# A hybrid attention, retention, state-space and pooling layer with an MLP

A Trainium2 kernel in raw Bass, and a series of changes to it. Each change is traced through the code, then its result is given.

The kernel runs a 256-token, 2048-wide layer: an input projection, four mixing branches with gates, an output projection, an MLP and a final gated step. Weights stream from HBM through a four-slot ring `raw`. The scalar engine copies each tile into a high part `whi`, the vector engine subtracts to form the low part `wlo`, and the tensor engine accumulates three products per tile into one of two PSUM buffers `acc`. Transposes and the branch computations use the two PSUM buffers `aux`, interleaved with gate tiles by `until(...)`. Counting semaphores such as `raw_in`, `hi_done`, `lo_done`, `tile_used` and `grp_free` order the engines.

## The inputs

The reference program's inputs, by name, type and shape:

~~~text
x: float32 [1, 256, 2048]
p: float32 [1, 1, 256, 256]
g_mix: float32 [1, 2048]
w_in: float32 [1, 2048, 12568]
w_cmp_k: float32 [1, 32, 64, 64]
w_cmp_v: float32 [1, 32, 64, 64]
s5_a_re: float32 [1, 32, 64]
s5_a_im: float32 [1, 32, 64]
s5_log_dt: float32 [1, 32]
s5_b_re: float32 [1, 32, 64, 16]
s5_b_im: float32 [1, 32, 64, 16]
s5_c_re: float32 [1, 32, 16, 64]
s5_c_im: float32 [1, 32, 16, 64]
s5_d: float32 [1, 512]
s5_w_glu: float32 [1, 512, 1024]
pool_w: float32 [1, 4, 128, 128]
pool_scale: float32 [1, 512]
w_branch: float32 [1, 4, 512, 2048]
w_out: float32 [1, 2048, 2048]
g_mlp: float32 [1, 2048]
w_mlp_up: float32 [1, 2048, 8192]
w_mlp_down: float32 [1, 8192, 2048]
w_ple_gate: float32 [1, 2048, 2048]
w_ple_proj: float32 [1, 256, 2048]
g_final: float32 [2048]
~~~

## The kernel

This version passes the check below. Parts that the changes do not touch are left out, as marked.

~~~python
import math
from contextlib import ExitStack
import numpy as np
import concourse.bass as bass
from concourse import mybir
F32 = mybir.dt.float32
F32R = mybir.dt.float32r
ALU = mybir.AluOpType
ACT = mybir.ActivationFunctionType
AX_X = mybir.AxisListType.X
P = 128
D = 2048
S = 256
TT = S // P
KT = D // P
CW = 512
TK = 2
NCH = D // CW
TPU = KT // TK
BW = D // 4
NH, NG, DH = 8, 2, 64
R = NH // NG
NCMP = (S - 32) // 16 + 1
CP = 32
RH, RD = 4, 128
SG, SN, SC = 32, 64, 16
ST = SG * SN // P
TH = P
EPS = 1e-6
NEG = -1e30
FF = 4 * D
NFG = FF // D
PD = 256
# ... lines 34 to 42 left out
ZS = RG0 + BW
NZ = -(-ZS // CW)
ZLAST = ZS - (NZ - 1) * CW
U_MG = NZ
U_GP = U_MG + 4 * NCH
U_BR = U_GP + 1
U_WO = U_BR + NCH
U_FF = U_WO + NCH
U_PG = U_FF + NFG * 2 * NCH
U_END = U_PG + NCH
TILES = U_END * TPU
T_MG = U_MG * TPU
G_MG = NZ
G_GP = G_MG + 4 * NCH
G_BR = G_GP + 2 + NCH
G_WO = G_BR + 4 * NCH
G_FF = G_WO + NCH
G_PG = G_FF + NFG * 2 * NCH
TP_RET, TP_GLU, TP_M = 0, 1, 2
TP_H = TP_M + NCH
TP_FF = TP_H + NCH
TP_P = TP_FF + NFG * NCH
X_LOADS = [(0, TPU - 1), (1, 1)]
X_SQUARES = [(0, TPU - 1), (1, 2)]
X_SCALED = 4
RING = 4
AHEAD = RING - 1
WARM = 4
LOADED = 7
A_BAND, A_POOL, A_SEL, A_QTR, A_KTR, A_CS, A_PCT = 2, 4, 6, 7, 8, 9, 13
A_HEAD = [14 + 4 * i for i in range(NH)]
A_RTR = A_HEAD[-1] + 5
A_RS = [A_RTR + 2 + i for i in range(RH)]
A_U5 = A_RS[-1] + 1
A_RQUAD = A_U5 + 2
A_S5 = [A_RQUAD + 2 + 7 * n + (11 if n >= 4 else 0) for n in range(8)]
A_END = 4 * NCH * TPU
def hybrid_layer(nc, a, out):
    ctx = ExitStack()
    with ctx:
        offset = [-(-nc.sbuf_base // 32) * 32]
        names = [0]
        def at(off, shape, dt=F32):
            names[0] += 1
            return nc.alloc_sbuf_tensor_at(f"sb{names[0]}", [P, *shape], dt, offset=off).ap()
        def size(shape):
            return 4 * int(np.prod(shape))
        class Region:
            def __init__(self, off, nbytes):
                self.off, self.end = off, off + nbytes
            def __call__(self, *shape, dt=F32):
                off, self.off = self.off, -(-(self.off + size(shape)) // 32) * 32
                assert self.off <= self.end, (self.off, self.end)
                return at(off, shape, dt)
        def region(nbytes):
            off = offset[0]
            offset[0] += nbytes
            return off, nbytes
        KB = 1024
# ... lines 102 to 204 left out
        psum = [ctx.enter_context(nc.psum_tensor(f"ps{i}", [P, 2 * CW], F32)) for i in range(4)]
        acc = psum[:2]
        aux = psum[2:]
        def sem(name):
            return ctx.enter_context(nc.semaphore(name))
        raw_in = [sem(f"raw_in{i}") for i in range(RING)]
        hi_done = sem("hi_done")
        lo_done = sem("lo_done")
        tile_used = sem("tile_used")
        grp_free = sem("grp_free")
        tp_in = sem("tp_in")
        tp_hi = sem("tp_hi")
        tp_lo = sem("tp_lo")
        x_in = [sem(f"x_in{i}") for i in range(TT)]
        xt_in = [sem(f"xt_in{i}") for i in range(TPU)]
        g_in = sem("g_in")
        zeros_done = sem("zeros_done")
        x_lo = sem("x_lo")
        x_hi = sem("x_hi")
        p_in = sem("p_in")
        const_in = sem("const_in")
        pool_in = sem("pool_in")
        cmp_in = sem("cmp_in")
        mask_in = sem("mask_in")
        ret_in = sem("ret_in")
        h_in = sem("h_in")
        fin_in = sem("fin_in")
        s5_in = sem("s5_in")
        s5_b_in = [sem(f"s5_b_in{i}") for i in range(2)]
        rot_in = sem("rot_in")
# ... lines 235 to 258 left out
        C = CW
        def cols(w, r0, c0, width=C):
            rows = slice(r0, r0 + TK * P) if isinstance(r0, int) else bass.ds(r0, TK * P)
            cs = slice(c0, c0 + width) if isinstance(c0, int) else bass.ds(c0, width)
            return w[rows, cs].rearrange("(k p) n -> p k n", p=P)
        def load_tile(sp, u, j, src, width=C):
            if not isinstance(u, int) or u * TPU + j >= RING:
                sp.wait_ge(lo_done, u * TPU + (j - RING + 1))
            s = j % RING
            sp.dma_start(raw[:, s, :].rearrange("p (k n) -> p k n", k=TK)[:, :, 0:width], src)\
                .then_inc(raw_in[s], 16)
        def split_hi(act, u, j):
            if isinstance(u, int) and u * TPU + j >= TILES:
                return
            act.wait_ge(raw_in[j % RING], u * (16 * TPU // RING) + 16 * (j // RING + 1))
            if not isinstance(u, int) or u * TPU + j >= RING:
                act.wait_ge(tile_used, u * TPU + (j - RING + 1))
            act.activation(whi[:, j % RING, :], raw[:, j % RING, :], ACT.Copy).then_inc(hi_done, 1)
        def split_lo(eng, u, j):
            if isinstance(u, int) and u * TPU + j >= TILES:
                return
            eng.wait_ge(hi_done, u * TPU + (j + 1))
            eng.tensor_tensor(wlo[:, j % RING, :], raw[:, j % RING, :], whi[:, j % RING, :].bitcast(F32),
                              ALU.subtract).then_inc(lo_done, 1)
        def products(pe, u, j, g, par, x_hi, x_lo, kt, first, last, width=C):
            if first:
                if not isinstance(g, int) or g >= 2:
                    pe.wait_ge(grp_free, 2 * g - 2)
            pe.wait_ge(lo_done, u * TPU + (j + 1))
            s = j % RING
            for k in range(TK):
                w_h = whi[:, s, k * C:k * C + width]
                w_l = wlo[:, s, k * C:k * C + width]
                for tt in range(TT):
                    o = acc[par][:, tt * C:tt * C + width]
                    xh = x_hi[:, kt + k, tt * P:(tt + 1) * P]
                    xl = x_lo[:, kt + k, tt * P:(tt + 1) * P]
                    pe.matmul(o, xh, w_h, start=first and k == 0, stop=False)
                    pe.matmul(o, xh, w_l, start=False, stop=False)
                    mm = pe.matmul(o, xl, w_h, start=False, stop=last and k == TK - 1)
            mm.then_inc(tile_used, 1)
        def group_ready(eng, u, j):
            eng.wait_ge(tile_used, u * TPU + (j + 1))
        def quad_in(pe, n, par, src):
            if not isinstance(n, int) or n >= 2:
                pe.wait_ge(tp_lo, n - 1)
            for k in range(4):
                for tt in range(TT):
                    mm = pe.transpose(aux[par][:, k * S + tt * P:k * S + (tt + 1) * P], src(k, tt), ident[:, :])
            mm.then_inc(tp_in, 1)
        def quad_hi(act, n, par, dst, scale=None):
            act.wait_ge(tp_in, n + 1)
            if scale is None:
                act.activation(dst.rearrange("p k t -> p (k t)"), aux[par][:, :], ACT.Copy).then_inc(tp_hi, 1)
                return
            for k in range(4):
                i = act.activation(dst[:, k, :], aux[par][:, k * S:(k + 1) * S], ACT.Copy, scale=scale[:, k:k + 1])
            i.then_inc(tp_hi, 1)
        def quad_lo(v, n, par, dst, hi, scale=None):
            v.wait_ge(tp_hi, n + 1)
            if scale is None:
                v.tensor_tensor(dst.rearrange("p k t -> p (k t)"), aux[par][:, :],
                                hi.rearrange("p k t -> p (k t)").bitcast(F32), ALU.subtract).then_inc(tp_lo, 1)
                return
            for k in range(4):
                i = v.scalar_tensor_tensor(out=dst[:, k, :], in0=aux[par][:, k * S:(k + 1) * S],
                                           scalar=scale[:, k:k + 1], in1=hi[:, k, :].bitcast(F32),
                                           op0=ALU.mult, op1=ALU.subtract)
            i.then_inc(tp_lo, 1)
        def features(x, tt, k):
            return x[:, tt, k * P:(k + 1) * P]
        def interleaved(step):
            at_tile = [0]
            def until(n):
                while at_tile[0] < min(n, A_END):
                    step(at_tile[0])
                    at_tile[0] += 1
            return until
        gate_mem = nc.dram_tensor("gate_mem", (4 * NCH, P, TT * CW), F32, kind="Internal").ap()
        block = ctx.enter_context(nc.Block())
        @block.sync
        def _(sp):
            sp.dma_start(g_mix[:, :], a["g_mix"]).then_inc(g_in, 16)
            for i in range(NZ):
                width = C if i < NZ - 1 else ZLAST
                for j in range(TPU):
                    if i == 0:
                        sp.dma_start(xt[:, TK * j:TK * (j + 1), :], cols(a["xt"], j * TK * P, 0, S))\
                            .then_inc(xt_in[j], 16)
                    load_tile(sp, i, j, cols(a["w_mix"], j * TK * P, i * C, width), width)
                    if (i, j) in X_LOADS:
                        tt = X_LOADS.index((i, j))
                        sp.dma_start(xin[:, tt, :], a["x"][tt * P:(tt + 1) * P, :]).then_inc(x_in[tt], 16)
                if i == 1:
                    sp.dma_start(s5p[:, :, :], a["s5p"]).then_inc(const_in, 16)
                    sp.dma_start(ident[:, :], a["ident"]).then_inc(const_in, 16)
                    sp.dma_start(g_mlp[:, :], a["g_mlp"]).then_inc(const_in, 16)
                    sp.dma_start(s5_d[:, :], a["s5_d"]).then_inc(const_in, 16)
                    sp.dma_start(p_raw[:, :, :], a["pt"].rearrange("(k p) t -> p k t", p=P)).then_inc(p_in, 16)
                if i == 3:
                    sp.wait_ge(x_lo, TPU)
                    sp.wait_ge(ssq_done, TT)
                    sp.dma_start(w_cmp[:, :, :], a["w_cmp"]).then_inc(cmp_in, 16)
# ... lines 362 to 367 left out
            def gate_tile(t):
                i, j = t // TPU, t % TPU
                load_tile(sp, U_MG + i, j, cols(a["w_in"], j * TK * P, ZS + (i % 4) * D + (i // 4) * C))
                if j == LOADED and i:
                    gate_store(i - 1)
            def gate_store(i):
                sp.wait_ge(grp_free, 2 * (G_MG + i + 1))
                sp.dma_start(gate_mem[i], gstage[:, i % 2, :]).then_inc(gate_out[i % 2], 16)
# ... lines 376 to 379 left out
            sp.dma_start(cmask[:, :, :, :], a["cmask"]).then_inc(mask_in, 16)
            sp.dma_start(tri[:, :], a["tri"]).then_inc(mask_in, 16)
            sp.dma_start(rot[:, :, :, :], a["rot"]).then_inc(rot_in, 16)
            sp.dma_start(s5_b[0][:, :, :, :], a["s5_b"][0]).then_inc(s5_b_in[0], 16)
# ... lines 384 to 402 left out
            def gate_load(n, b):
                sp.dma_start(gates[:, b, :], gate_mem[4 * n + b]).then_inc(gate_in[b], 16)
# ... lines 405 to 431 left out
            for n in range(NCH):
                for j in range(TPU):
                    load_tile(sp, U_PG + n, j, cols(a["w_pg"], j * TK * P, n * C))
            for n in range(NCH):
                for tt in range(TT):
                    sp.wait_ge((out_dve, out_act)[tt], n + 1)
                    sp.dma_start(out[tt * P:(tt + 1) * P, n * C:(n + 1) * C], h[:, tt, n * C:(n + 1) * C])\
                        .then_inc(out_sem, 16)
            sp.wait_ge(out_sem, 16 * TT * NCH)
        @block.tensor
        def _(pe):
            pe.wait_ge(zeros_done, 1)
            for _ in range(WARM):
                pe.matmul(aux[0][:, 0:C], z[:, 0, 0:P], z[:, 0, 0:C], start=True, stop=True)
            for i in range(NZ):
                width = C if i < NZ - 1 else ZLAST
                for j in range(TPU):
                    if i == 0:
                        pe.wait_ge(x_lo, j + 1)
                    products(pe, i, j, i, i % 2, u_hi, u_lo, j * TK, j == 0, j == TPU - 1, width)
            def hidden_in(k):
                pe.wait_ge(grp_free, 2 * (G_WO + k + 1))
                quad_in(pe, TP_H + k, (TP_H + k) % 2, lambda kk, tt: features(h, tt, 4 * k + kk))
            def last_in(k):
                pe.wait_ge(grp_free, 2 * (G_PG - NCH + k + 1))
                quad_in(pe, TP_P + k, (TP_P + k) % 2, lambda kk, tt: features(h, tt, 4 * k + kk))
            def gate_tile(t):
                i, j = t // TPU, t % TPU
                products(pe, U_MG + i, j, G_MG + i, (G_MG + i) % 2, u_hi, u_lo, j * TK, j == 0, j == TPU - 1)
            until = interleaved(gate_tile)
            until(A_BAND)
            pe.wait_ge(grp_free, 2 * NZ)
# ... lines 464 to 499 left out
            def q_pairs(c0, o):
                for tt in range(TT):
                    mm = pe.transpose(o[:, tt * P:(tt + 1) * P], z[:, tt, c0:c0 + P], ident[:, :])
                return mm
            def q_block(hd, half):
                return hd // 2 if half == hd % 2 else NH // 2 + (hd + 1) // 2
            until(A_QTR)
# ... lines 507 to 515 left out
            mm.then_inc(sg["k_tr"], 1)
            pe.wait_ge(sg["xg_sb"], 1)
            q_pairs(Q0 + 4 * P - DH, aux[1][:, S:2 * S])
            pe.wait_ge(sg["q_sb"], 1)
            for k in range(4):
                mm = q_pairs(Q0 + k * P - DH, aux[0][:, k * S:(k + 1) * S])
            mm.then_inc(sg["q_tr"], 1)
            def cmp_scores(rr):
                for g in range(NG):
                    for tt in range(TT):
                        o = tt * C + (g * R + rr) * CP
                        mm = pe.matmul(aux[1][:, o:o + CP],
                                       q_t[tt * DH:(tt + 1) * DH, q_block(2 * rr + g, tt), tt * P:(tt + 1) * P],
                                       kc_t[tt * DH:(tt + 1) * DH, g, :], start=True, stop=True)
                return mm
            def scores(hd):
                if hd >= 1:
                    pe.wait_ge(sg["sc_exp"], 4 * hd)
                for tt in (1, 0):
                    n = (tt + 1) * P
                    for i in range(2):
                        o = i * C + (0 if tt else S)
                        mm = pe.matmul(aux[0][:, o:o + n],
                                       q_t[i * DH:(i + 1) * DH, q_block(hd, i), tt * P:(tt + 1) * P],
                                       k_t[i * DH:(i + 1) * DH, hd % 2, 0:n], start=True, stop=True)
                mm.then_inc(sg["sc_done"], 1)
            until(A_CS)
            pe.wait_ge(sg["k_sb"], 1)
            pe.wait_ge(sg["q_sb"], 2)
            cmp_scores(0)
            cmp_scores(1)
            until(A_CS + 1)
            cmp_scores(2)
            cmp_scores(3).then_inc(sg["cs_done"], 1)
            scores(0)
            until(A_PCT)
            pe.wait_ge(sg["pc_done"], 1)
            for g in range(NG):
                for tt in range(TT):
                    o = (g * TT + tt) * P
# ... lines 556 to 604 left out
            def ret_scores(hd):
                if hd >= 2:
                    pe.wait_ge(sg["rs_dec"], hd - 1)
                b = (hd % 2) * C
                pe.matmul(aux[0][:, b:b + S], rk_t[:, hd, 0:P], rq_t[:, hd, :], start=True, stop=True)
                pe.matmul(aux[0][:, b + S:b + 3 * P], rk_t[:, hd, P:S], rq_t[:, hd, P:S],
                          start=True, stop=True).then_inc(sg["rs_done"], 1)
# ... lines 612 to 615 left out
            for hd in range(RH):
# ... lines 617 to 626 left out
                pe.matmul(aux[1][:, C + hd * P:C + (hd + 1) * P], s_[:, 2 * P:3 * P], v(1),
                          start=False, stop=True).then_inc(sg["ry_done"], 1)
            until(A_U5)
            for k in range(4):
# ... lines 631 to 684 left out
            def merged_in(n):
                pe.wait_ge(sg["merged_done"], n + 1)
                quad_in(pe, TP_M + n, n % 2, lambda k, tt: merged[:, tt * C + k * P:tt * C + (k + 1) * P])
# ... lines 688 to 695 left out
            for n in range(NCH):
                for j in range(TPU):
                    g = G_WO + n
                    if n == 0 and j in (0, TPU - 2):
                        pe.wait_ge(tp_lo, TP_M + (NCH if j else NCH - 1))
                    products(pe, U_WO + n, j, g, g % 2, m_hi, m_lo, j * TK, j == 0, j == TPU - 1)
                    if n == 0 and j == 1:
# ... lines 703 to 705 left out
            def mlp_group(g, first, final):
                for n in range(2 * NCH):
                    up = n < NCH
                    for j in range(TPU):
                        if first and n == 0 and j in (0, TPU - 2):
                            pe.wait_ge(tp_lo, TP_H + (NCH if j else NCH - 1))
                        if n == NCH and j in (0, TPU - 2):
                            pe.wait_ge(tp_lo, g * NCH + (TP_FF + (NCH if j else NCH - 1)))
                        products(pe, g * (2 * NCH) + (U_FF + n), j, g * (2 * NCH) + (G_FF + n), (G_FF + n) % 2,
                                 v_hi if up else f_hi, v_lo if up else f_lo, j * TK, j == 0, j == TPU - 1)
# ... lines 716 to 722 left out
                        if final and j == 3 and n > NCH:
                            last_in(n - NCH - 1)
            mlp_group(0, True, False)
            with pe.Fori(1, NFG - 1) as g:
                mlp_group(g, False, False)
            mlp_group(NFG - 1, False, True)
            for n in range(NCH):
                for j in range(TPU):
                    g = G_PG + n
                    if n == 0 and j in (0, TPU - 2):
                        pe.wait_ge(tp_lo, TP_P + (NCH if j else NCH - 1))
                    products(pe, U_PG + n, j, g, g % 2, v_hi, v_lo, j * TK, j == 0, j == TPU - 1)
                    if n == 0 and j == 3:
                        last_in(NCH - 1)
        @block.scalar
        def _(act):
            act.wait_ge(zeros_done, 1)
            act.activation(rstd[:, 0, 0:1], z[:, 0, 0:1], ACT.Copy)
            act.wait_ge(g_in, 16)
            def x_high(j):
                act.wait_ge(xt_in[j], 16)
                for k in range(TK * j, TK * (j + 1)):
                    i = act.activation(u_hi[:, k, :], xt[:, k, :], ACT.Copy, scale=g_mix[:, k:k + 1])
                i.then_inc(x_hi, 1)
            def leave(i):
                group_ready(act, i, TPU - 1)
                width = C if i < NZ - 1 else ZLAST
                act.activation(z[:, 0, i * C:i * C + width], acc[i % 2][:, 0:width], ACT.Copy,
                               scale=rstd[:, 0, 0:1]).then_inc(grp_free, 1)
            for j in range(TPU):
                x_high(j)
                split_hi(act, 0, j)
            for i in range(NZ):
                for j in range(TPU):
                    if (i, j) in X_SQUARES:
                        tt = X_SQUARES.index((i, j))
                        act.wait_ge(x_in[tt], 16)
                        act.activation(xsq[:, tt, :], xin[:, tt, :], ACT.Square, accum_out=ssq[:, 0, tt:tt + 1])\
                            .then_inc(ssq_done, 1)
                    if (i, j) == (1, X_SCALED):
                        act.wait_ge(var_done, 1)
                        act.activation(rstd[:, 0, :], ssq[:, 0, :], ACT.Sqrt).then_inc(std_done, 1)
                        act.wait_ge(rstd_done, 1)
                        leave(0)
# ... lines 767 to 780 left out
            def gate_tile(t):
                i, j = t // TPU, t % TPU
                split_hi(act, U_MG + i, j + AHEAD)
                if j == TPU - 1:
                    group_ready(act, U_MG + i, j)
                    if i >= 2:
                        act.wait_ge(gate_out[i % 2], 16 * (i // 2))
                    for tt in range(TT):
                        act.activation(gstage[:, i % 2, tt * C:(tt + 1) * C],
                                       acc[(G_MG + i) % 2][:, tt * C:(tt + 1) * C],
                                       ACT.Sigmoid, scale=rstd[:, 0, tt:tt + 1]).then_inc(grp_free, 1)
            until = interleaved(gate_tile)
            until(A_BAND)
            act.wait_ge(sg["pool_band"], 1)
            act.activation(pool_t[:, :, :].rearrange("p g t -> p (g t)"), aux[0][:, :], ACT.Copy)\
                .then_inc(sg["pool_copied"], 1)
            until(A_POOL)
            act.wait_ge(sg["pool_mixed"], 1)
            for g in range(4):
                act.activation(o_hi[:, 8 + g, :], aux[0][:, g * S:(g + 1) * S], ACT.Copy, scale=pool_s[:, g:g + 1])\
                    .then_inc(sg["pool_hi"], 1)
            def q_heads(half):
                act.wait_ge(sg["q_tr"], half + 1)
                if half:
                    act.activation(q_t[:, NH, :], aux[1][:, S:2 * S], ACT.Copy, scale=DH ** -0.5)
                act.activation(q_t[:, 4 * half:4 * half + 4, :].rearrange("p k t -> p (k t)"), aux[0][:, :], ACT.Copy,
                               scale=DH ** -0.5).then_inc(sg["q_sb"], 1)
            until(A_QTR)
            q_heads(0)
            until(A_KTR)
            act.wait_ge(sg["k_tr"], 1)
            act.activation(k_t[:, :, :].rearrange("p k t -> p (k t)"), aux[1][:, C:2 * C], ACT.Copy).then_inc(sg["k_sb"], 1)
            q_heads(1)
            act.activation(ngate[:, :, :], z[:, :, NG0:NG0 + 3 * NH], ACT.Sigmoid).then_inc(sg["ngate_done"], 1)
            until(A_CS + 3)
            act.wait_ge(sg["cs_sub"], 1)
            act.activation(pc[:, :, :, :].rearrange("p t h n -> p (t h n)"),
                           pc[:, :, :, :].rearrange("p t h n -> p (t h n)"), ACT.Exp).then_inc(sg["cs_exp"], 1)
            for hd in range(NH):
# ... lines 820 to 829 left out
                if hd >= 2:
                    act.wait_ge(sg["pv_done"], hd // 2)
                act.activation(prob_t[:, hd % 2, 0:C], aux[1][:, 0:C], ACT.Copy).then_inc(sg["pt_sb"], 1)
                act.activation(prob_t[:, hd % 2, C:6 * P].rearrange("p (i k) -> p i k", i=2),
                               aux[0][:, :].rearrange("p (i k) -> p i k", i=2)[:, :, 3 * P:4 * P], ACT.Copy)\
# ... lines 835 to 843 left out
            act.wait_ge(sg["rq_tr"], 1)
            act.activation(rq_t[:, :, :].rearrange("p k t -> p (k t)"), aux[0][:, :], ACT.Copy).then_inc(sg["rq_sb"], 1)
            act.wait_ge(sg["rk_tr"], 1)
            act.activation(rk_t[:, :, :].rearrange("p k t -> p (k t)"), aux[1][:, :], ACT.Copy).then_inc(sg["rk_sb"], 1)
            until(A_RTR + 1)
            act.activation(rgate[:, :, :], z[:, :, RG0:RG0 + BW], ACT.Silu).then_inc(sg["rgate_done"], 1)
# ... lines 850 to 863 left out
            act.wait_ge(sg["u5_tr"], 1)
            act.activation(u5_t[:, :, :].rearrange("p k t -> p (k t)"), aux[0][:, :], ACT.Copy).then_inc(sg["u5_sb"], 1)
            for q in range(4):
                until(A_S5[2 * q + 2] + 5 if q < 3 else A_S5[7] + 9)
                act.wait_ge(sg["y5_done"], q + 1)
                act.activation(y5[:, :], y5[:, :], ACT.Gelu_apprx_tanh).then_inc(sg["y5_gelu"], 1)
                act.wait_ge(sg["y5_gelu"], q + 1)
                act.activation(y_hi[:, q, :], y5[:, :], ACT.Copy).then_inc(sg["y5_hi"], 1)
            act.wait_ge(p_in, 16)
            act.wait_ge(sg["bu_done"], 4 * TT)
            act.activation(p_hi[:, :, :], p_raw[:, :, :], ACT.Copy).then_inc(pt_hi, 1)
            until(A_END)
            for j in range(TPU):
                split_hi(act, U_GP, j + AHEAD)
                if j == 1:
                    group_ready(act, U_GP, 1)
                    act.activation(glu_s, acc[G_GP % 2][:, :], ACT.Sigmoid).then_inc(grp_free, 2)
            quad_hi(act, TP_GLU, 1, o_hi[:, 4:8, :])
            def merged_hi(n):
                quad_hi(act, TP_M + n, n % 2, m_hi[:, 4 * n:4 * n + 4, :])
            def hidden_hi(k):
                quad_hi(act, TP_H + k, (TP_H + k) % 2, v_hi[:, 4 * k:4 * k + 4, :], g_mlp[:, 4 * k:4 * k + 4])
            def last_hi(k):
                quad_hi(act, TP_P + k, (TP_P + k) % 2, v_hi[:, 4 * k:4 * k + 4, :])
# ... lines 888 to 899 left out
            def mlp_group(g, first, final):
                for n in range(2 * NCH):
# ... lines 902 to 919 left out
                    if n < NCH:
                        group_ready(act, u, TPU - 1)
                        for tt in range(TT):
                            act.activation(relu[n % 2][:, tt * C:(tt + 1) * C],
                                           acc[(G_FF + n) % 2][:, tt * C:(tt + 1) * C], ACT.Relu,
                                           scale=rstd[:, 1, tt:tt + 1]).then_inc(grp_free, 1)
            mlp_group(0, True, False)
            with act.Fori(1, NFG - 1) as g:
                mlp_group(g, False, False)
            mlp_group(NFG - 1, False, True)
            def last_squares(n):
                for tt in range(TT):
                    act.wait_ge(h_done, TT * n + tt + 1)
                    act.activation(pp[:, tt, n * C:(n + 1) * C], h[:, tt, n * C:(n + 1) * C], ACT.Square,
                                   accum_out=ssq_last[:, tt, n:n + 1]).then_inc(last_ssq, 1)
# ... lines 935 to 951 left out
            for n in range(NCH):
                hc = h[:, 1, n * C:(n + 1) * C]
                act.activation(hc, hc, ACT.Copy, scale=rstd[:, 2, 1:2]).then_inc(out_act, 1)
        @block.gpsimd
        def _(gp):
            gp.memset(z[:, 0, 0:C], 0.0).then_inc(zeros_done, 1)
        @block.vector
        def _(v):
            done = [0]
            def link(ins):
                done[0] += 1
                ins.then_inc(dve, 1)
                v.wait_ge(dve, done[0])
            def mean_square(n):
                v.wait_ge(ssq_done, TT * (n + 1))
                v.tensor_scalar(ssq[:, n, :], ssq[:, n, :], 1.0 / D, EPS, ALU.mult, ALU.add).then_inc(var_done, 1)
            def inverse(n):
                v.wait_ge(std_done, n + 1)
                v.reciprocal(rstd[:, n, :], rstd[:, n, :]).then_inc(rstd_done, 1)
            sm = lambda i: small[:, i, :]
            def s5_angles():
# ... lines 973 to 988 left out
                link(v.tensor_tensor(sm(7), sm(6), sm(7), ALU.max))
                v.tensor_scalar(sm(7), sm(7), -1.0, math.pi / 2, ALU.mult, ALU.add).then_inc(sg["s5_th"], 1)
            def s5_numerator():
                v.wait_ge(sg["s5_sin"], 2)
                v.wait_ge(sg["s5_exp"], 1)
                link(v.tensor_tensor(sm(10), sm(2), sm(9), ALU.mult))
                link(v.tensor_scalar(sm(10), sm(10), -1.0, None, ALU.add))
                link(v.tensor_tensor(sm(11), sm(2), sm(8), ALU.mult))
                link(v.tensor_tensor(sm(12), s5p[:, 0, :], s5p[:, 0, :], ALU.mult))
                link(v.tensor_tensor(sm(13), s5p[:, 1, :], s5p[:, 1, :], ALU.mult))
                link(v.tensor_tensor(sm(14), sm(12), sm(13), ALU.add))
                link(v.reciprocal(sm(14), sm(14)))
# ... lines 1001 to 1011 left out
            def s5_power(k):
                c0, s0, c1, s1 = (20 + 2 * k + i for i in range(4))
                link(v.tensor_tensor(sm(12), sm(c0), sm(c0), ALU.mult))
                link(v.tensor_tensor(sm(13), sm(s0), sm(s0), ALU.mult))
                link(v.tensor_tensor(sm(c1), sm(12), sm(13), ALU.subtract))
                link(v.tensor_tensor(sm(12), sm(c0), sm(s0), ALU.mult))
                link(v.tensor_scalar(sm(s1), sm(12), 2.0, None, ALU.mult))
            def s5_double(half, k, parts=("cos", "sin")):
                c, s_ = rot_c[half], rot_s[half]
                n = 2 ** k
# ... lines 1022 to 1034 left out
                if "sin" in parts:
                    link(v.tensor_tensor(a_, c[:, :, 0:n], sk, ALU.mult))
                    link(v.tensor_tensor(b_, s_[:, :, 0:n], ck, ALU.mult))
                    link(v.tensor_tensor(s_[:, :, n:2 * n], a_, b_, ALU.add))
            def leave(i):
                group_ready(v, i, TPU - 1)
                width = C if i < NZ - 1 else ZLAST
                v.tensor_scalar(z[:, 1, i * C:i * C + width], acc[i % 2][:, C:C + width], rstd[:, 0, 1:2], None,
                                ALU.mult).then_inc(grp_free, 1)
            for j in range(TPU):
                v.wait_ge(x_hi, j + 1)
                for k in range(TK * j, TK * (j + 1)):
                    i = v.scalar_tensor_tensor(out=u_lo[:, k, :], in0=xt[:, k, :], scalar=g_mix[:, k:k + 1],
                                               in1=u_hi[:, k, :].bitcast(F32), op0=ALU.mult, op1=ALU.subtract)
                i.then_inc(x_lo, 1)
                split_lo(v, 0, j)
            for i in range(NZ):
                for j in range(TPU):
                    if (i, j) == (1, X_SCALED - 1):
                        mean_square(0)
                    if (i, j) == (1, X_SCALED):
                        inverse(0)
                        v.wait_ge(rstd_done, 1)
                        leave(0)
                    if i * TPU + j + AHEAD >= TPU:
                        split_lo(v, i, j + AHEAD)
                    if i == 5 and j == 1:
                        s5_numerator()
# ... lines 1063 to 1076 left out
            def gate_tile(t):
                split_lo(v, U_MG + t // TPU, t % TPU + AHEAD)
# ... lines 1079 to 1095 left out
            v.tensor_copy(cmp_part[:, :, P:P + DH],
                          aux[1][:, C:C + 2 * P].rearrange("p (a e) -> p a e", a=2)[:, :, DH:P]).then_inc(sg["cmp_sb"], 1)
            until(A_SEL)
            v.wait_ge(sg["xg_sum"], 1)
            v.wait_ge(sg["xg_zero"], 1)
            for rr in range(R):
                rows = slice(rr * CP, (rr + 1) * CP)
                v.tensor_copy(xg[rows, 2 * rr:2 * rr + 2, :].rearrange("p g e -> p (g e)"), aux[1][rows, 0:NG * DH])
            v.tensor_copy(kc_t[:, :, :].rearrange("p g n -> p (g n)"), aux[1][:, P:P + NG * CP]).then_inc(sg["xg_sb"], 1)
            until(A_CS + 1)
            v.wait_ge(sg["cs_done"], 1)
            v.wait_ge(mask_in, 32)
            sc = aux[1][:, :].rearrange("p (t x) -> p t x", t=TT)[:, :, 0:NH * CP]\
                .rearrange("p t (h n) -> p t h n", h=NH)
            def bc_mask(which, tt):
                return cmask[:, which, tt:tt + 1, :].to_broadcast([P, NH, CP])
            for tt in range(TT):
                link(v.tensor_tensor(pc[:, tt, :, :], sc[:, tt, :, :], bc_mask(0, tt), ALU.add))
            link(v.tensor_reduce(cstat[:, 0, :, :], pc[:, :, :, :], AX_X, ALU.max))
            for tt in range(TT):
                i = v.tensor_tensor(pc[:, tt, :, :], pc[:, tt, :, :],
                                    cstat[:, 0, tt, :].rearrange("p (h o) -> p h o", o=1).to_broadcast([P, NH, CP]),
                                    ALU.subtract)
                link(i)
            v.sem_inc(sg["cs_sub"], 1)
            until(A_CS + 3)
            v.wait_ge(sg["cs_exp"], 1)
            for tt in range(TT):
                link(v.tensor_tensor(pc[:, tt, :, :], pc[:, tt, :, :], bc_mask(1, tt), ALU.mult))
            link(v.tensor_reduce(cstat[:, 1, :, :], pc[:, :, :, :], AX_X, ALU.add))
            link(v.tensor_scalar(cstat[:, 2, :, :], cstat[:, 1, :, :], 1e-30, None, ALU.max))
            link(v.reciprocal(cstat[:, 3, :, :], cstat[:, 2, :, :]))
            v.wait_ge(sg["ngate_done"], 1)
            link(v.tensor_tensor(cstat[:, 2, :, :], cstat[:, 3, :, :], ngate[:, :, 0:NH], ALU.mult))
            for tt in range(TT):
                i = v.tensor_tensor(pc[:, tt, :, :], pc[:, tt, :, :],
                                    cstat[:, 2, tt, :].rearrange("p (h o) -> p h o", o=1).to_broadcast([P, NH, CP]),
                                    ALU.mult)
                link(i)
# ... lines 1135 to 1138 left out
            def rotate(i):
                c0, tt = (RQ0, RK0)[i // 2], i % 2
                x = z[:, tt, c0:c0 + BW]
                heads = x.rearrange("p (h d) -> p h d", h=RH)
                sw = x.rearrange("p (h i two) -> p h i two", h=RH, two=2)[:, :, :, ::-1]
                cs = rot[:, 0, tt:tt + 1, :].to_broadcast([P, RH, P])
                sn = rot[:, 1, tt:tt + 1, :].to_broadcast([P, RH, P])
                link(v.tensor_tensor(rtmp[:, :].rearrange("p (h i two) -> p h i two", h=RH, two=2), sw,
                                     sn.rearrange("p h (i two) -> p h i two", two=2), ALU.mult))
                link(v.tensor_tensor(heads, heads, cs, ALU.mult))
                v.tensor_tensor(x, x, rtmp[:, :], ALU.add).then_inc(sg["rot_done"], 1)
            for hd in range(NH):
                until(A_HEAD[hd])
                v.wait_ge(sg["sc_done"], hd + 1)
                both = aux[0][:, :].rearrange("p (i k) -> p i k", i=2)
                s1, s0 = both[:, :, 0:S], both[:, :, S:S + P]
                for i in range(2):
                    edge = both[:, i, P:3 * P].rearrange("p (b k) -> p b k", b=2)
                    link(v.tensor_tensor(edge, edge, tri[:, :].rearrange("p (o k) -> p o k", o=1).to_broadcast([P, 2, P]),
                                         ALU.add))
                v.tensor_reduce(stat[:, hd, 0:2], s1, AX_X, ALU.max, negate=True)
                v.tensor_reduce(stat[:, hd, 2:4], s0, AX_X, ALU.max, negate=True).then_inc(sg["sc_max"], 1)
                until(A_HEAD[hd] + 1)
                v.wait_ge(sg["sc_exp"], 4 * hd + 4)
                link(v.reciprocal(stat[:, hd, 8:12], stat[:, hd, 4:8]))
                for n, tt in enumerate((1, 0)):
                    link(v.tensor_tensor(stat[:, hd, 12 + 2 * n:14 + 2 * n], stat[:, hd, 8 + 2 * n:10 + 2 * n],
                                         ngate[:, tt, NH + hd % 2 * R + hd // 2:3 * NH:NH], ALU.mult))
                for n, (o, w) in enumerate(((0, S), (S, S), (C, P), (C + P, P))):
                    i = v.tensor_scalar(prob[:, hd % 2, o:o + w], prob[:, hd % 2, o:o + w], stat[:, hd, 12 + n:13 + n],
                                        None, ALU.mult)
                i.then_inc(sg["sc_scaled"], 1)
# ... lines 1171 to 1194 left out
            v.wait_ge(sg["ry_ssq"], TT * RH)
            v.tensor_scalar(rstat[:, 0, :], rstat[:, 0, :], 1.0 / RD, EPS, ALU.mult, ALU.add).then_inc(sg["ry_var"], 1)
            v.wait_ge(sg["ry_std"], 1)
            link(v.reciprocal(rstat[:, 2, :], rstat[:, 1, :]))
# ... lines 1199 to 1209 left out
            def s5_sum(q):
                v.wait_ge(sg["c_done"], 2 * q + 2)
                if q:
                    v.wait_ge(sg["y5_lo"], q)
                v.scalar_tensor_tensor(out=y5[:, :], in0=u5_t[:, q, :], scalar=s5_d[:, q:q + 1],
                                       in1=aux[1][:, (q % 2) * C:(q % 2) * C + S], op0=ALU.mult, op1=ALU.add)\
                    .then_inc(sg["y5_done"], 1)
            def s5_low(q):
                v.wait_ge(sg["y5_hi"], q + 1)
                v.tensor_tensor(y_lo[:, q, :], y5[:, :], y_hi[:, q, :].bitcast(F32), ALU.subtract)\
                    .then_inc(sg["y5_lo"], 1)
# ... lines 1221 to 1295 left out
            v.wait_ge(pt_hi, 1)
            v.tensor_tensor(p_lo[:, :, :], p_raw[:, :, :], p_hi[:, :, :].bitcast(F32), ALU.subtract).then_inc(pt_lo, 1)
            until(A_END)
            for j in range(TPU):
# ... lines 1300 to 1315 left out
            def merged_lo(n):
                quad_lo(v, TP_M + n, n % 2, m_lo[:, 4 * n:4 * n + 4, :], m_hi[:, 4 * n:4 * n + 4, :])
            def hidden_lo(k):
                quad_lo(v, TP_H + k, (TP_H + k) % 2, v_lo[:, 4 * k:4 * k + 4, :], v_hi[:, 4 * k:4 * k + 4, :],
                        g_mlp[:, 4 * k:4 * k + 4])
            def last_lo(k):
                quad_lo(v, TP_P + k, (TP_P + k) % 2, v_lo[:, 4 * k:4 * k + 4, :], v_hi[:, 4 * k:4 * k + 4, :])
# ... lines 1323 to 1344 left out
            def add_residual(n, par):
                hc = h[:, :, n * C:(n + 1) * C]
                v.tensor_tensor(hc, acc[par][:, :].rearrange("p (t n) -> p t n", t=TT), hc, ALU.add)\
                    .then_inc(grp_free, 2)
# ... lines 1349 to 1385 left out
            def weigh(n):
                for tt in range(TT):
                    v.wait_ge(last_ssq, TT * n + tt + 1)
                    hc = h[:, tt, n * C:(n + 1) * C]
                    v.tensor_tensor(hc, hc, g_fin[:, n * C:(n + 1) * C], ALU.mult).then_inc(h_weighted, 1)
            for n in range(NCH):
# ... lines 1392 to 1399 left out
                for tt in range(TT):
# ... lines 1401 to 1403 left out
                    link(v.tensor_tensor(ga, ga, pp[:, tt, n * C:(n + 1) * C], ALU.mult))
                    v.tensor_tensor(hc, hc, ga, ALU.add).then_inc(h_done, 1)
            v.wait_ge(last_ssq, TT * NCH)
            link(v.tensor_reduce(ssq[:, 2, :], ssq_last[:, :, :], AX_X, ALU.add))
            v.tensor_scalar(ssq[:, 2, :], ssq[:, 2, :], 1.0 / D, EPS, ALU.mult, ALU.add).then_inc(var_done, 1)
            weigh(NCH - 1)
            inverse(2)
# ... lines 1411 to 1415 left out
def band_matrix():
    t = np.arange(S)
    out = np.zeros((S, 4, S), np.float32)
    for g, w in enumerate((2, 4, 8, 16)):
        inside = (t[None, :] >= t[:, None]) & (t[None, :] < t[:, None] + w)
        out[:, g] = inside / np.minimum(t + 1, w)[None, :] - (t[None, :] == t[:, None])
    return np.ascontiguousarray(out.reshape(TT, P, 4, S).transpose(1, 2, 0, 3))
def rotation():
    angle = np.repeat(1.0 / 10000.0 ** np.linspace(0.0, 1.0, RD // 2), 2)
    angle = np.arange(S)[:, None] * angle[None, :]
    sign = np.where(np.arange(RD) % 2 == 0, -1.0, 1.0)
    both = np.stack([np.cos(angle), np.sin(angle) * sign]).reshape(2, TT, P, RD)
    return np.ascontiguousarray(both.transpose(2, 0, 1, 3).astype(np.float32))
def decays():
    gamma = 1.0 - 2.0 ** (-5.0 - np.arange(RH))
    rel = np.arange(S)[None, :] - np.arange(P)[:, None]
    d = np.where(rel >= 0, gamma[:, None, None] ** np.maximum(rel, 0), 0.0) * RD ** -0.5
    d = np.concatenate([d, d[:, :, :P]], axis=2)
    return np.ascontiguousarray(d.transpose(1, 0, 2).astype(np.float32))
def compressed_mask():
    t, n = np.arange(S)[:, None], np.arange(CP)[None, :]
    seen = (n < NCMP) & (16 * n + 31 <= t)
    both = np.stack([np.where(seen, 0.0, NEG), seen.astype(np.float64)]).reshape(2, TT, P, CP)
    return np.ascontiguousarray(both.transpose(2, 0, 1, 3).astype(np.float32))
def block_sums():
    sel = np.zeros((4, NG, 16, NG, 2, R, CP), np.float32)
    for g in range(NG):
        for half in range(2):
            for n in range(NCMP):
                sel[:, g, n + half, g, half, :, n] = 1.0
    return np.ascontiguousarray(sel.reshape(P, 2 * NG, P))
def kernel(x, p, g_mix, w_in, w_cmp_k, w_cmp_v, s5_a_re, s5_a_im, s5_log_dt, s5_b_re, s5_b_im,
# ... lines 1448 to 1453 left out
    def by_partition(v):
        return np.ascontiguousarray(np.asarray(v).reshape(-1, P).T)
    def states(v):
        return np.asarray(v)[0].reshape(ST, P).T
# ... lines 1458 to 1493 left out
    aps = {k[3:]: nc.dram_tensor(k, v.shape, mybir.dt.from_np(v.dtype), kind="ExternalInput").ap()
           for k, v in arrays.items()}
    out = nc.dram_tensor("out", (S, D), F32, kind="ExternalOutput").ap()
# ... lines 1497 to 1500 left out
~~~

## The check

Each version is built for the chip and then run in the instruction-level simulator with its race detector on. The run must end, and the outputs must be finite and agree with the reference within bounds. A version can fail by a data race (a PSUM bank conflict among them), a semaphore race, a deadlock, NaN or inf, wrong values, a read of memory that it has not written, or a refusal by the build. The simulator fills memory that was never written with NaN and refuses most reads of bytes that still belong to an earlier tile.

## Change 1, to the kernel above

This one passes the check and is taken as given; a later change starts from it.

~~~diff
--- before.py
+++ after.py
@@ -219,6 +219,9 @@
         xt_in = [sem(f"xt_in{i}") for i in range(TPU)]
         g_in = sem("g_in")
         zeros_done = sem("zeros_done")
+        first_in = [sem(f"first_in{i}") for i in range(RING)]
+        first_hi = sem("first_hi")
+        first_lo = sem("first_lo")
         x_lo = sem("x_lo")
         x_hi = sem("x_hi")
         p_in = sem("p_in")
~~~

## Change 2, on top of change 1

~~~diff
--- before.py
+++ after.py
@@ -341,14 +341,22 @@
         block = ctx.enter_context(nc.Block())
         @block.sync
         def _(sp):
-            sp.dma_start(g_mix[:, :], a["g_mix"]).then_inc(g_in, 16)
+            def first_tile(j):
+                if j >= RING:
+                    sp.wait_ge(lo_done, j - RING + 1)
+                for k in range(TK):
+                    row = (j * TK + k) * P
+                    sp.dma_start(raw[:, j % RING, k * C:(k + 1) * C], a["w_mix"][row:row + P, 0:C])\
+                        .then_inc((raw_in if k else first_in)[j % RING], 16)
             for i in range(NZ):
                 width = C if i < NZ - 1 else ZLAST
                 for j in range(TPU):
                     if i == 0:
                         sp.dma_start(xt[:, TK * j:TK * (j + 1), :], cols(a["xt"], j * TK * P, 0, S))\
                             .then_inc(xt_in[j], 16)
-                    load_tile(sp, i, j, cols(a["w_mix"], j * TK * P, i * C, width), width)
+                        first_tile(j)
+                    else:
+                        load_tile(sp, i, j, cols(a["w_mix"], j * TK * P, i * C, width), width)
                     if (i, j) in X_LOADS:
                         tt = X_LOADS.index((i, j))
                         sp.dma_start(xin[:, tt, :], a["x"][tt * P:(tt + 1) * P, :]).then_inc(x_in[tt], 16)
@@ -446,12 +454,31 @@
             pe.wait_ge(zeros_done, 1)
             for _ in range(WARM):
                 pe.matmul(aux[0][:, 0:C], z[:, 0, 0:P], z[:, 0, 0:C], start=True, stop=True)
+            def first_products(j):
+                s = j % RING
+                for k in range(TK):
+                    w_h, w_l = whi[:, s, k * C:(k + 1) * C], wlo[:, s, k * C:(k + 1) * C]
+                    xh = lambda tt: u_hi[:, j * TK + k, tt * P:(tt + 1) * P]
+                    xl = lambda tt: u_lo[:, j * TK + k, tt * P:(tt + 1) * P]
+                    o = lambda tt: acc[0][:, tt * C:(tt + 1) * C]
+                    pe.wait_ge(x_hi, j + 1)
+                    pe.wait_ge(hi_done if k else first_hi, j + 1)
+                    for tt in range(TT):
+                        pe.matmul(o(tt), xh(tt), w_h, start=j == 0 and k == 0, stop=False)
+                    pe.wait_ge(x_lo, j + 1)
+                    for tt in range(TT):
+                        pe.matmul(o(tt), xl(tt), w_h, start=False, stop=False)
+                    pe.wait_ge(lo_done if k else first_lo, j + 1)
+                    for tt in range(TT):
+                        mm = pe.matmul(o(tt), xh(tt), w_l, start=False, stop=j == TPU - 1 and k == TK - 1)
+                mm.then_inc(tile_used, 1)
             for i in range(NZ):
                 width = C if i < NZ - 1 else ZLAST
                 for j in range(TPU):
                     if i == 0:
-                        pe.wait_ge(x_lo, j + 1)
-                    products(pe, i, j, i, i % 2, u_hi, u_lo, j * TK, j == 0, j == TPU - 1, width)
+                        first_products(j)
+                    else:
+                        products(pe, i, j, i, i % 2, u_hi, u_lo, j * TK, j == 0, j == TPU - 1, width)
             def hidden_in(k):
                 pe.wait_ge(grp_free, 2 * (G_WO + k + 1))
                 quad_in(pe, TP_H + k, (TP_H + k) % 2, lambda kk, tt: features(h, tt, 4 * k + kk))
@@ -739,9 +766,17 @@
                         last_in(NCH - 1)
         @block.scalar
         def _(act):
+            act.dma_start(g_mix[:, :], a["g_mix"]).then_inc(g_in, 16)
             act.wait_ge(zeros_done, 1)
             act.activation(rstd[:, 0, 0:1], z[:, 0, 0:1], ACT.Copy)
             act.wait_ge(g_in, 16)
+            def first_split(j):
+                for k in range(TK):
+                    act.wait_ge((raw_in if k else first_in)[j % RING], 16 * (j // RING + 1))
+                    if j >= RING and k == 0:
+                        act.wait_ge(tile_used, j - RING + 1)
+                    act.activation(whi[:, j % RING, k * C:(k + 1) * C], raw[:, j % RING, k * C:(k + 1) * C], ACT.Copy)\
+                        .then_inc(hi_done if k else first_hi, 1)
             def x_high(j):
                 act.wait_ge(xt_in[j], 16)
                 for k in range(TK * j, TK * (j + 1)):
@@ -754,7 +789,7 @@
                                scale=rstd[:, 0, 0:1]).then_inc(grp_free, 1)
             for j in range(TPU):
                 x_high(j)
-                split_hi(act, 0, j)
+                first_split(j)
             for i in range(NZ):
                 for j in range(TPU):
                     if (i, j) in X_SQUARES:
@@ -1050,7 +1085,11 @@
                     i = v.scalar_tensor_tensor(out=u_lo[:, k, :], in0=xt[:, k, :], scalar=g_mix[:, k:k + 1],
                                                in1=u_hi[:, k, :].bitcast(F32), op0=ALU.mult, op1=ALU.subtract)
                 i.then_inc(x_lo, 1)
-                split_lo(v, 0, j)
+                for k in range(TK):
+                    v.wait_ge(hi_done if k else first_hi, j + 1)
+                    part = slice(k * C, (k + 1) * C)
+                    v.tensor_tensor(wlo[:, j % RING, part], raw[:, j % RING, part], whi[:, j % RING, part].bitcast(F32),
+                                    ALU.subtract).then_inc(lo_done if k else first_lo, 1)
             for i in range(NZ):
                 for j in range(TPU):
                     if (i, j) == (1, X_SCALED - 1):
~~~

The change loads, splits and multiplies the first group's weight tiles in halves, counts first halves on `first_in` per ring slot, and moves the `g_mix` load to the scalar queue. Two things are to be checked: whether `lo_done` covers both halves of a `raw` slot before `first_tile` refills it, and whether each `first_in[j % RING]` has at most one DMA in flight.

`lo_done` rises once per tile, on the subtraction with `k == 1`. The `k == 0` subtraction stands before it, and VectorE's queue is strict FIFO, so both vector reads of the slot are over. The vector waits on `first_hi` and then `hi_done` at `j + 1` place both scalar reads earlier still. `sp.wait_ge(lo_done, j - RING + 1)` therefore frees both halves: tile 4 waits for count 1, which is tile 0.

Eight tiles over four slots give each `first_in[j % RING]` two loads, waited for at 16 and 32. The second is issued behind that same `lo_done`, which follows the scalar wait for the first load's full 16, so one load is in flight.

`raw_in` still gains 16 per tile, 32 per slot in group 0, which matches `u * (16 * TPU // RING)` for group 1. `first_products` waits for `x_hi`, `x_lo` and each half's split semaphores, and raises `tile_used` once per tile on its last matmul. `first_split` waits for that count before it rewrites a slot. `g_in` has one load of 16.

Verdict: it passes the check.

Result: the version passed the check.

## Change 3, to the kernel above

~~~diff
--- before.py
+++ after.py
@@ -540,6 +540,7 @@
                                        k_t[i * DH:(i + 1) * DH, hd % 2, 0:n], start=True, stop=True)
                 mm.then_inc(sg["sc_done"], 1)
             until(A_CS)
+            pe.wait_ge(sg["xg_sb"], 1)
             pe.wait_ge(sg["k_sb"], 1)
             pe.wait_ge(sg["q_sb"], 2)
             cmp_scores(0)
@@ -801,8 +802,6 @@
                     .then_inc(sg["pool_hi"], 1)
             def q_heads(half):
                 act.wait_ge(sg["q_tr"], half + 1)
-                if half:
-                    act.activation(q_t[:, NH, :], aux[1][:, S:2 * S], ACT.Copy, scale=DH ** -0.5)
                 act.activation(q_t[:, 4 * half:4 * half + 4, :].rearrange("p k t -> p (k t)"), aux[0][:, :], ACT.Copy,
                                scale=DH ** -0.5).then_inc(sg["q_sb"], 1)
             until(A_QTR)
~~~

The change adds a tensor-engine wait on `xg_sb` ahead of `cmp_scores(0)` and removes from `q_heads` the scalar copy of `aux[1][:, S:2 * S]` into `q_t[:, NH, :]`. Two things are to be checked: whether the reads of `aux[1]` are complete before `cmp_scores` writes there, and whether every block of `q_t` that `q_block` can name is written before it is read.

`cmp_scores` writes `aux[1]` columns 0 to 255 and 512 to 767. The vector engine copies columns 0 to 191 out, the last copy raising `xg_sb`; the `cmp_sb` copy from the upper bank stands earlier in its queue. The scalar copy of columns 512 to 1023 raises `k_sb`. The tensor engine waits for both, and the added `xg_sb` wait repeats one it passed before `q_pairs(Q0 + 4 * P - DH, aux[1][:, S:2 * S])`. These reads are complete.

`q_block` returns `NH // 2 + (hd + 1) // 2` where `half` differs from `hd % 2`. With `NH` = 8, head 7 in half 0 gives 4 + 4, block 8. The write left in `q_heads` fills blocks `4 * half` to `4 * half + 3`, so 0 to 7 over both calls. The deleted line carried the extra pair from `aux[1]` into `q_t[:, NH, :]`, and that pair now stays in PSUM.

At `rr` = 3, `g` = 1, `tt` = 0, `cmp_scores(3)` reads `q_t[0:64, 8, 0:128]`. Those bytes are not `q_t` data, and the check refuses the read. `scores(7)` names block 8 again, later.

Verdict: it reads memory that it has not written, or goes out of bounds.

Result: the version read memory that it had not written, or went out of bounds.

~~~text
RuntimeError: Attempt to read data for sbuf tensor sb42_90 (id: 47) accessed memory that's potentially conflicting with
  - sb38_86 (line 87, 
~~~

## Change 4, on top of change 2

~~~diff
--- before.py
+++ after.py
@@ -476,9 +476,8 @@
                 width = C if i < NZ - 1 else ZLAST
                 for j in range(TPU):
                     if i == 0:
-                        first_products(j)
-                    else:
-                        products(pe, i, j, i, i % 2, u_hi, u_lo, j * TK, j == 0, j == TPU - 1, width)
+                        pe.wait_ge(x_lo, j + 1)
+                    products(pe, i, j, i, i % 2, u_hi, u_lo, j * TK, j == 0, j == TPU - 1, width)
             def hidden_in(k):
                 pe.wait_ge(grp_free, 2 * (G_WO + k + 1))
                 quad_in(pe, TP_H + k, (TP_H + k) % 2, lambda kk, tt: features(h, tt, 4 * k + kk))
~~~

The change returns the tensor engine's first group from `first_products` to a wait on `x_lo` followed by `products`, while loads and splits stay in halves. Two things are to be checked: whether `lo_done` at `j + 1` covers both halves of `whi` and `wlo` that `products` reads, and whether `tile_used` still rises once per tile, after the last read of its slot.

`lo_done` rises by one per tile, on the vector subtraction with `k == 1`. That instruction follows the `k == 0` one in VectorE's strict FIFO queue, so both 512-column halves of `wlo` are written. Each subtraction waited for its scalar half, on `first_hi` and then `hi_done` at `j + 1`, so both halves of `whi` are written too. `products` waits `pe.wait_ge(lo_done, u * TPU + (j + 1))`, which is `j + 1` for `u` = 0. The `x_lo` wait in front covers `u_lo`, and `u_hi` as well, because the vector waits on `x_hi` first.

`products` attaches one `mm.then_inc(tile_used, 1)` to the last of its 12 matmuls. The Trainium skill, in "TensorE: Matmul & The Clock Gate", states that matmuls complete in program order, so count `j + 1` follows every read of slot `j % RING`. `first_split` waits for `tile_used` at `j - RING + 1` before it rewrites `whi`, and the vector rewrites `wlo` behind `first_hi`. `first_lo`, on which `first_products` waited, is still raised, and an increment blocks nobody.

Verdict: it passes the check.

Result: the version passed the check.

## Change 5, to the kernel above

~~~diff
--- before.py
+++ after.py
@@ -1118,7 +1118,7 @@
                                     ALU.subtract)
                 link(i)
             v.sem_inc(sg["cs_sub"], 1)
-            until(A_CS + 3)
+            until(A_CS + 2)
             v.wait_ge(sg["cs_exp"], 1)
             for tt in range(TT):
                 link(v.tensor_tensor(pc[:, tt, :, :], pc[:, tt, :, :], bc_mask(1, tt), ALU.mult))
@@ -1150,12 +1150,11 @@
             for hd in range(NH):
                 until(A_HEAD[hd])
                 v.wait_ge(sg["sc_done"], hd + 1)
-                both = aux[0][:, :].rearrange("p (i k) -> p i k", i=2)
-                s1, s0 = both[:, :, 0:S], both[:, :, S:S + P]
-                for i in range(2):
-                    edge = both[:, i, P:3 * P].rearrange("p (b k) -> p b k", b=2)
-                    link(v.tensor_tensor(edge, edge, tri[:, :].rearrange("p (o k) -> p o k", o=1).to_broadcast([P, 2, P]),
-                                         ALU.add))
+                s1 = aux[0][:, 0:C].rearrange("p (i k) -> p i k", i=2)
+                s0 = aux[0][:, C:C + S].rearrange("p (i k) -> p i k", i=2)
+                tri2 = tri[:, :].rearrange("p (o k) -> p o k", o=1).to_broadcast([P, 2, P])
+                link(v.tensor_tensor(s1[:, :, P:S], s1[:, :, P:S], tri2, ALU.add))
+                link(v.tensor_tensor(s0, s0, tri2, ALU.add))
                 v.tensor_reduce(stat[:, hd, 0:2], s1, AX_X, ALU.max, negate=True)
                 v.tensor_reduce(stat[:, hd, 2:4], s0, AX_X, ALU.max, negate=True).then_inc(sg["sc_max"], 1)
                 until(A_HEAD[hd] + 1)
~~~

The change moves the vector engine's wait on `cs_exp` one gate tile earlier and takes `s1` and `s0` from separate halves of `aux[0]`, with one mask addition each. Two things are to be checked: whether the scalar engine can reach `cs_exp` with the tiles split before `until(A_CS + 2)`, and whether `s1` and `s0` name the columns where `scores` writes those products.

Before its wait on `cs_sub` the scalar engine runs gate steps 0 to 11. Step 11 splits tile 14 and needs `tile_used` through tile 10; the load of tile 14 needs `lo_done` through tile 10. With `until(A_CS + 2)` the vector engine has run steps 0 to 10, which split tiles through 13, and `v.sem_inc(sg["cs_sub"], 1)` stands before its wait. The tensor engine reaches tile 10 behind `scores(0)`, which has no wait at head 0. The scalar engine reaches `cs_exp`, so this place holds.

`scores` writes at `o = i * C + (0 if tt else S)`. For `tt` = 1 that is columns 0–255 and 512–767; for `tt` = 0 it is 256–383 and 768–895. The new `s1` covers 0–255 and 256–511, and `s0` covers 512–639 and 640–767.

The additions of `tri2` land on 128–255, 384–511, 512–639 and 640–767. The diagonal blocks are 128–255, 256–383, 640–767 and 768–895. Both `tt` = 0 blocks stay unmasked, so tokens 0–127 weigh later keys, and 512–639 is masked though it is no diagonal block. The attention values are wrong.

Verdict: it gives wrong values.

Result: the version gave wrong values.

~~~text
output 0 (1, 256, 2048): relative error 7.164e-02 (under 2e-2 is asked for); farthest at (0, 0, 1724): 2.2676658630371094 for 0.7828390002250671
~~~

## Change 6, to the kernel above

~~~diff
--- before.py
+++ after.py
@@ -525,7 +525,7 @@
                     for tt in range(TT):
                         o = tt * C + (g * R + rr) * CP
                         mm = pe.matmul(aux[1][:, o:o + CP],
-                                       q_t[tt * DH:(tt + 1) * DH, q_block(2 * rr + g, tt), tt * P:(tt + 1) * P],
+                                       q_t[tt * DH:(tt + 1) * DH, 2 * rr + g, tt * P:(tt + 1) * P],
                                        kc_t[tt * DH:(tt + 1) * DH, g, :], start=True, stop=True)
                 return mm
             def scores(hd):
@@ -535,8 +535,7 @@
                     n = (tt + 1) * P
                     for i in range(2):
                         o = i * C + (0 if tt else S)
-                        mm = pe.matmul(aux[0][:, o:o + n],
-                                       q_t[i * DH:(i + 1) * DH, q_block(hd, i), tt * P:(tt + 1) * P],
+                        mm = pe.matmul(aux[0][:, o:o + n], q_t[i * DH:(i + 1) * DH, hd, tt * P:(tt + 1) * P],
                                        k_t[i * DH:(i + 1) * DH, hd % 2, 0:n], start=True, stop=True)
                 mm.then_inc(sg["sc_done"], 1)
             until(A_CS)
~~~

The change makes `cmp_scores` and `scores` index the blocks of `q_t` directly, by `2 * rr + g` and by `hd`, in place of `q_block`. Two things are to be checked: whether block `2 * rr + g` holds, in partition half `tt`, the head that `cmp_scores` pairs with `kc_t`, and whether block `hd` holds head `hd` in both partition halves that `scores` reads.

`cmp_scores` pairs head `2 * rr + g` with `kc_t[..., g, :]`, taking the query from partition half `tt`. `q_heads(1)` fills blocks 4 to 7 from `q_pairs(Q0 + k * P - DH, ...)`, whose 128 columns become partitions. Block `4 + k` thus holds head `2 * k - 1` in partitions 0–63 and head `2 * k` in 64–127. At `rr` = 2, `g` = 0 the change reads block 4 for head 4: half 0 holds the 64 columns in front of `Q0`, no query head, and half 1 holds head 0. This place breaks.

`q_block` names the lower blocks by `hd // 2 if half == hd % 2`, so a block `b` below 4 holds heads `2 * b` and `2 * b + 1`. `scores(hd)` now reads block `hd` in both halves: `hd` = 1 finds heads 2 and 3, and `hd` = 7 finds heads 5 and 6. Of the 16 pairs of head and half, only head 0 in half 0 is right.

Blocks 0 to 7 are all written behind `q_sb`, so each read is legal, but the scores belong to other heads and the output values are wrong.

Verdict: it gives wrong values.

Result: the version gave wrong values.

~~~text
output 0 (1, 256, 2048): relative error 1.379e-01 (under 2e-2 is asked for); farthest at (0, 1, 357): -1.1399472951889038 for -2.0399129390716553
~~~
